# Finish stages rebuilt around an accumulating DMA, and their steps moved in the manual schedule to fit the 13 `dbl` slots

A Trainium2 kernel in Tile, reviewed for correctness before it was run.

## The reference

~~~python
import jax, jax.numpy as jnp
from jax import lax
import numpy as np
D_MODEL = 2048
BATCH = 1
SEQ = 2048
DEPTH = 1
DEC_BATCH = 8
DEC_SEQ = 8
PAST_LEN = 16384
PAGE_SIZE = 128
D_MIX = D_MODEL
LRU_WIDTH = D_MIX // 2
LRU_HEADS = 8
LRU_HEAD_DIM = LRU_WIDTH // LRU_HEADS
LRU_C = 8.0
CONV_WIDTH = 4
SGU_WIDTH = D_MIX - LRU_WIDTH
SGU_HEADS = 8
SGU_HEAD_DIM = SGU_WIDTH // SGU_HEADS
CHUNK = 128
PROJ_WIDTH = 2 * LRU_WIDTH + 3 * SGU_WIDTH
EPS = 1e-6
kernel_name = "hymba_rglru_chunk_sgu_decode_step"
def rms_norm(x, g):
    xf = x.astype(jnp.float32)
    y = xf * lax.rsqrt(jnp.mean(xf * xf, axis=-1, keepdims=True) + EPS)
    return (y * g.astype(jnp.float32)).astype(x.dtype)
def causal_depthwise_conv(xb, buf, w, b):
    T = xb.shape[1]
    xp = jnp.concatenate([buf.astype(xb.dtype), xb], axis=1)
    y = b + xp[:, 0:T] * w[0]
    for k in range(1, CONV_WIDTH):
        y = y + xp[:, k:k + T] * w[k]
    return y, xp[:, -(CONV_WIDTH - 1):]
def rg_lru(x, reset, h0, w_r, b_r, w_i, b_i, lam):
    N, T, W = x.shape
    xh = x.reshape(N, T, LRU_HEADS, LRU_HEAD_DIM)
    r = jax.nn.sigmoid(jnp.einsum('nthi,hij->nthj', xh, w_r) + b_r).reshape(N, T, W).astype(jnp.float32)
    i = jax.nn.sigmoid(jnp.einsum('nthi,hij->nthj', xh, w_i) + b_i).reshape(N, T, W).astype(jnp.float32)
    log_a = -LRU_C * r * jax.nn.softplus(-lam.astype(jnp.float32))
    a = jnp.exp(log_a)
    mult = jnp.sqrt(-jnp.expm1(2.0 * log_a))
    rs = reset[None, :, None]
    mult = jnp.where(rs, 1.0, mult)
    a = jnp.where(rs, 0.0, a)
    bterm = mult * i * x.astype(jnp.float32)
    bterm = bterm.at[:, 0].add(a[:, 0] * h0.astype(jnp.float32))
    def combine(c1, c2):
        a1, b1 = c1
        a2, b2 = c2
        return a1 * a2, a2 * b1 + b2
    _, h = lax.associative_scan(combine, (a, bterm), axis=1)
    return h.astype(x.dtype), h[:, -1].astype(h0.dtype)
def chunk_spatial_gating(u, v, w_s, b_s):
    N, T, W = u.shape
    L = min(T, CHUNK)
    n_chunks = T // L
    mask = jnp.tril(jnp.ones((L, L), dtype=bool))
    ws = jnp.where(mask[None], w_s[:, :L, :L], 0.0).astype(v.dtype)
    vc = v.reshape(N, n_chunks, L, SGU_HEADS, SGU_HEAD_DIM)
    s = jnp.einsum('hts,ncshd->ncthd', ws, vc) + b_s[:, :L].T[None, None, :, :, None]
    return u * s.reshape(N, T, W)
def mixer_layer(x, pos0, conv_buf, h0, pre_g, post_g, w_in, conv_w, conv_b,
                w_r, b_r, w_i, b_i, lam, sgu_g, w_s, b_s, w_out):
    T = x.shape[1]
    z = rms_norm(x, pre_g)
    proj = z @ w_in
    o1 = LRU_WIDTH
    o2 = o1 + LRU_WIDTH
    o3 = o2 + SGU_WIDTH
    o4 = o3 + SGU_WIDTH
    xr, gr, u, v, gs = (proj[..., :o1], proj[..., o1:o2], proj[..., o2:o3],
                        proj[..., o3:o4], proj[..., o4:])
    xc, new_buf = causal_depthwise_conv(xr, conv_buf, conv_w, conv_b)
    reset = (pos0 + jnp.arange(T)) == 0
    hr, h_last = rg_lru(xc, reset, h0, w_r, b_r, w_i, b_i, lam)
    br = hr * jax.nn.silu(gr)
    u = jax.nn.gelu(u)
    v = rms_norm(jax.nn.gelu(v), sgu_g)
    bs = chunk_spatial_gating(u, v, w_s, b_s) * jax.nn.silu(gs)
    out = jnp.concatenate([br, bs], axis=-1) @ w_out
    y = x + rms_norm(out, post_g)
    return y, new_buf, h_last, v
def setup_inputs(seed: int = 0) -> dict:
    key = jax.random.key(seed)
    ks = jax.random.split(key, 20)
    f32 = jnp.float32
    a_c = jax.random.uniform(ks[9], (DEPTH, LRU_WIDTH), f32, 0.9, 0.999)
    a = a_c ** (1.0 / LRU_C)
    lam = jnp.log(a) - jnp.log1p(-a)
    return {
        "x_prompt": jax.random.normal(ks[0], (BATCH, SEQ, D_MODEL), f32),
        "x_sample": jax.random.normal(ks[1], (DEC_BATCH, DEC_SEQ, D_MODEL), f32),
        "state_rglru_conv": jax.random.normal(ks[2], (DEPTH, DEC_BATCH, CONV_WIDTH - 1, LRU_WIDTH), f32),
        "state_rglru_h": 0.5 * jax.random.normal(ks[3], (DEPTH, DEC_BATCH, LRU_WIDTH), f32),
        "pre_norm_g": 1.0 + 0.02 * jax.random.normal(ks[4], (DEPTH, D_MODEL), f32),
        "post_norm_g": 1.0 + 0.02 * jax.random.normal(ks[5], (DEPTH, D_MODEL), f32),
        "w_in": jax.random.normal(ks[6], (DEPTH, D_MODEL, PROJ_WIDTH), f32) * D_MODEL ** -0.5,
        "conv_w": jax.random.normal(ks[7], (DEPTH, CONV_WIDTH, LRU_WIDTH), f32) * CONV_WIDTH ** -0.5,
        "conv_b": 0.01 * jax.random.normal(ks[8], (DEPTH, LRU_WIDTH), f32),
        "w_rgate": jax.random.normal(ks[10], (DEPTH, LRU_HEADS, LRU_HEAD_DIM, LRU_HEAD_DIM), f32) * LRU_HEAD_DIM ** -0.5,
        "b_rgate": 0.01 * jax.random.normal(ks[11], (DEPTH, LRU_HEADS, LRU_HEAD_DIM), f32),
        "w_igate": jax.random.normal(ks[12], (DEPTH, LRU_HEADS, LRU_HEAD_DIM, LRU_HEAD_DIM), f32) * LRU_HEAD_DIM ** -0.5,
        "b_igate": 0.01 * jax.random.normal(ks[13], (DEPTH, LRU_HEADS, LRU_HEAD_DIM), f32),
        "lru_lambda": lam,
        "sgu_norm_g": 1.0 + 0.02 * jax.random.normal(ks[14], (DEPTH, SGU_WIDTH), f32),
        "w_spatial": jax.random.normal(ks[15], (DEPTH, SGU_HEADS, CHUNK, CHUNK), f32) * CHUNK ** -0.5,
        "b_spatial": 1.0 + 0.02 * jax.random.normal(ks[16], (DEPTH, SGU_HEADS, CHUNK), f32),
        "w_out": jax.random.normal(ks[17], (DEPTH, D_MIX, D_MODEL), f32) * D_MIX ** -0.5,
    }
def reference(x_prompt, x_sample, state_rglru_conv, state_rglru_h, pre_norm_g, post_norm_g,
              w_in, conv_w, conv_b, w_rgate, b_rgate, w_igate, b_igate, lru_lambda,
              sgu_norm_g, w_spatial, b_spatial, w_out):
    yp = x_prompt
    ys = x_sample
    conv_p, h_p, conv_s, h_s, v_s = [], [], [], [], []
    for l in range(DEPTH):
        params = (pre_norm_g[l], post_norm_g[l], w_in[l], conv_w[l], conv_b[l],
                  w_rgate[l], b_rgate[l], w_igate[l], b_igate[l], lru_lambda[l],
                  sgu_norm_g[l], w_spatial[l], b_spatial[l], w_out[l])
        buf0 = jnp.zeros((yp.shape[0], CONV_WIDTH - 1, LRU_WIDTH), yp.dtype)
        hz = jnp.zeros((yp.shape[0], LRU_WIDTH), state_rglru_h.dtype)
        yp, cb_p, hl_p, _ = mixer_layer(yp, 0, buf0, hz, *params)
        ys, cb_s, hl_s, vs = mixer_layer(ys, PAST_LEN, state_rglru_conv[l], state_rglru_h[l], *params)
        conv_p.append(cb_p)
        h_p.append(hl_p)
        conv_s.append(cb_s)
        h_s.append(hl_s)
        v_s.append(vs)
    return (yp, ys, jnp.stack(conv_p), jnp.stack(h_p), jnp.stack(conv_s), jnp.stack(h_s), jnp.stack(v_s))
_drawn_inputs = setup_inputs
def setup_inputs(seed=0):
    import zlib
    import numpy as np
    out = dict(_drawn_inputs(seed))
    spreads = {}
    factors = {'post_norm_g': 10.944,
     'b_rgate': 22.653,
     'b_igate': 8.0,
     'sgu_norm_g': 8.181,
     'b_spatial': 14.913}
    for name, (base, spread) in spreads.items():
        noise = np.random.default_rng([zlib.crc32(name.encode()), seed]).standard_normal(out[name].shape)
        drawn = base * np.exp(spread * noise) if base else spread * noise
        out[name] = __import__('jax').numpy.asarray(drawn.astype(out[name].dtype))
    for name, factor in factors.items():
        out[name] = (out[name] * factor).astype(out[name].dtype)
    return out
~~~

## The kernel before

This version deadlocked:

~~~text
DeadlockException: Deadlock detected!
Tile wraw1_w_v_0_0_P3_10241 (needed by I-10242, InstDMACopy from kernel.py::145) is waiting for a slot of tag 'wraw' of pool 'wp' (bufs=3); all of that tag's slots are held by wraw1_w_v_0_1_B21_10156, wraw1_w_v_0_2_B21_10189, wraw1_w_v_0_3_B21_10214.
Tile fx0_3_10197 (needed by I-10199, InstDMACopy from kernel.py::513) is waiting for a slot of tag 'dbl' of pool 'dp' (bufs=13); all of that tag's slots are held by U1v_10054, fo0_2_10161, fo0_3_10196, fx0_0_10104, fx0_1_10139, fx0_2_10162, gr1_6_9751, i1_6_10193, r1_6_10135, xc1_0_8479, xc1_2_8972, xc1_4_9471, xc1_6_9970.
If the tiles on a line above must be live at the same time, raise bufs= for their tag or give some of them another tag.
  line 1148, in kernel: with tile.TileContext(nc) as tc:
~~~

Parts that the change does not touch are left out, as marked.

~~~python
from collections import defaultdict
from contextlib import ExitStack
import concourse.bass as bass
import concourse.tile as tile
from concourse import mybir
from concourse.masks import make_identity
from concourse._compat import with_exitstack
F32 = mybir.dt.float32
F32R = mybir.dt.float32r
AF = mybir.ActivationFunctionType
ALU = mybir.AluOpType
AX = mybir.AxisListType
P = 128
D = 2048
KT = D // P
NH = 8
EPS = 1e-6
PROMPT = 2048
NS = 8
LS = 8
SAMP = NS * LS
TP = 512
TH = TP // 2
NG = PROMPT // TP
# ... lines 25 to 27 left out
HALF = KT // 2
Q = 512
W = 1024
DW = 516
CUTS = [slice(0, 256), slice(256, 512), slice(512, 1024)]
HOIST = 50
SPREAD = (2, 5, 8, 11)
LOOK = 3
LOADS = 6
C_PRE, C_POST, C_CW, C_CB, C_BR, C_BI, C_LAM, C_SG = 0, 16, 32, 64, 72, 80, 88, 96
C_N = 104
PROD = ["B11", "P4", "P2", "B21", "P3", "P1", "B22"]
ACTS = ["A11", "A22", "E", "A12", "D3", "D1", "F"]
@with_exitstack
def hybrid_layer(ctx: ExitStack, tc: tile.TileContext, a):
    nc = tc.nc
    PSUM = bass.MemoryType.PSUM
    cp = ctx.enter_context(tc.tile_pool(name="cp", bufs=1))
    wp = ctx.enter_context(tc.tile_pool(name="wp", bufs=3))
    mp = ctx.enter_context(tc.tile_pool(name="mp", bufs=2))
    dp = ctx.enter_context(tc.tile_pool(name="dp", bufs=13))
    hp = ctx.enter_context(tc.tile_pool(name="hp", bufs=1, space=bass.MemoryType.DRAM))
    ps_g = ctx.enter_context(tc.tile_pool(name="ps_g", bufs=6, space=PSUM))
    ps_a = ctx.enter_context(tc.tile_pool(name="ps_a", bufs=2, space=PSUM))
    first = ExitStack()
    zp = first.enter_context(tc.tile_pool(name="zp", bufs=KT))
    gp = first.enter_context(tc.tile_pool(name="gp", bufs=1))
    bp = first.enter_context(tc.tile_pool(name="bp", bufs=14))
    def blk(name, dt=F32):
        return bp.tile([P, T0 + 3], dt, tag="blk", name=name)
    def dbl(name, dt=F32):
        return dp.tile([P, 2, DW], dt, tag="dbl", name=name)
    def flat(t, n):
        return t.rearrange("p a c -> p (a c)")[:, :n]
    def aux(name):
        return ps_a.tile([P, 512], F32, tag="ax", name=name)
    def bank(name):
        return ps_g.tile([P, 512], F32, tag="gm", name=name)
    cv = cp.tile([P, C_N], F32, name="cv")
    nc.sync.dma_start(cv, a["cvec"])
    ident = cp.tile([P, P], F32, name="ident")
    ones = cp.tile([P, P], F32, name="ones")
# ... lines 70 to 73 left out
    def load_consts():
        wst = cp.tile([P, NH, P], F32, name="wst")
# ... lines 76 to 78 left out
        wss = gp.tile([SAMP, NH, SAMP], F32, name="wss")
# ... lines 80 to 84 left out
        bsb = cp.tile([P, NH, P], F32, name="bsb")
        b = a["b_s"]
        later(nc.gpsimd.dma_start(bsb, bass.AP(tensor=b.tensor, offset=b.offset, ap=[[0, P], [P, NH], [1, P]])))
        st_c = gp.tile([P, NH, NS, 3], F32, name="st_c")
        later(nc.gpsimd.dma_start(st_c, a["st_conv"]))
        st_h = gp.tile([P, NH, NS], F32, name="st_h")
        later(nc.gpsimd.dma_start(st_h, a["st_h"]))
        return wst, wss, bsb, st_c, st_h
    def decay_rate():
        lam = cv[:, C_LAM:C_LAM + NH]
        t = [gp.tile([P, NH], F32, name=f"lm{i}") for i in range(5)]
# ... lines 96 to 107 left out
        pos = cp.tile([P, NH], F32, name="rate_p")
        neg = cp.tile([P, NH], F32, name="rate_n")
# ... lines 110 to 112 left out
    hcar = cp.tile([P, NH], F32, name="hcar")
    ccar = cp.tile([P, NH, 3], F32, name="ccar")
    ncs = gp.tile([P, NH, NS, 3], F32, name="ncs")
    nhs = gp.tile([P, NH, NS], F32, name="nhs")
    state = {}
    def rsqrt_small(ss, n, out, name):
        w = ss.shape[-1]
        s = mp.tile([P, 2, 8], F32, tag="rsm", name=f"rsm{name}")
# ... lines 121 to 139 left out
    def load_one(n):
        key, src = queue[n]
        src = src()
        raw = wp.tile([P, W], F32, tag="wraw", name="wraw" + "_".join(str(x) for x in key))
# ... lines 144 to 146 left out
    def hi_one(n):
        key = queue[n][0]
        raw = state["raw", key]
        h = wp.tile([P, W], F32R, tag="wh", name="wh" + "_".join(str(x) for x in key))
# ... lines 151 to 153 left out
    def lo_one(n):
        key = queue[n][0]
        raw, h = state.pop(("raw", key)), state.pop(("wh", key))
        l = wp.tile([P, W], F32R, tag="wl", name="wl" + "_".join(str(x) for x in key))
# ... lines 158 to 160 left out
    ONE = {"load": load_one, "hi": hi_one, "lo": lo_one}
# ... lines 162 to 174 left out
    IN_PAIRS = [(s * NH + h, s * NH + h + 1) for s in (0, 1, 2, 4) for h in range(0, NH, 2)]
# ... lines 176 to 185 left out
    def make_sums(unit):
# ... lines 187 to 192 left out
        def put(k, x):
            sums[unit, k] = hp.tile([P, W], F32, name=f"{k}_{nm}")
# ... lines 195 to 207 left out
    def row_rstd(acc, name):
        st = mp.tile([P, 5], F32, tag="rsS", name=f"rsS{name}")
        rt = mp.tile([P, 5], F32, tag="rsT", name=f"rsT{name}")
        rb = (mp if name[0] == "o" else gp).tile([P, T0], F32, tag=f"rsB{name}", name=f"rsB{name}", bufs=1)
# ... lines 212 to 248 left out
    def ztiles(name, k):
        return [zp.tile([P, T0], F32R, tag=f"z{c}", name=f"{name}{c}_{k}") for c in "hl"]
# ... lines 251 to 263 left out
    def z_do(k):
# ... lines 265 to 268 left out
        add_squares("xacc", k, x, "x0", k in SPREAD)
    def norm_a(kind):
        state["nrm", kind] = row_rstd(state.pop(f"{kind}acc"), f"{kind}0")
    def norm_b(kind):
        row_bcast(state.pop(("nrm", kind)), f"{kind}0")
    def cz_do(ks):
# ... lines 275 to 323 left out
    def scaled(job, dst):
        rb = state["rxB"]
        for p, o, n in cm_banks(job):
            nc.vector.tensor_mul(dst[:, o:o + n], p, rb[:, o:o + n])
    def conv(xr, xc, h):
        w = [col(C_CW + 8 * k, h) for k in range(4)]
        nc.scalar.activation(xc[:, :TP], xr[:, :TP], AF.Identity, bias=col(C_CB, h), scale=w[0])
        for k in range(1, 4):
            nc.vector.scalar_tensor_tensor(xc[:, :TP], xr[:, k:k + TP], w[k], xc[:, :TP],
                                           op0=ALU.mult, op1=ALU.add)
        nc.vector.tensor_copy(ccar[:, h, :], xr[:, TP:TP + 3])
    def on_xr(job):
# ... lines 336 to 338 left out
        scaled(job, xr[:, 3:])
        xc = blk(f"xc0_{h}")
        conv(xr, xc, h)
        w = [col(C_CW + 8 * k, h) for k in range(4)]
        xs = gp.tile([P, NS, LS + 3], F32, tag="xs", name=f"xsm{h}", bufs=2)
        later(nc.vector.tensor_copy(xs[:, :, :3], st_c[:, h]))
        nc.vector.tensor_copy(xs[:, :, 3:], xr[:, 3 + TP:3 + T0].rearrange("p (s l) -> p s l", s=NS))
        xcs = xc[:, TP:T0].rearrange("p (s l) -> p s l", s=NS)
        nc.scalar.activation(xcs, xs[:, :, :LS], AF.Identity, bias=col(C_CB, h), scale=w[0])
        for k in range(1, 4):
            nc.vector.scalar_tensor_tensor(xcs, xs[:, :, k:k + LS], w[k], xcs, op0=ALU.mult, op1=ALU.add)
        nc.vector.tensor_copy(ncs[:, h], xs[:, :, LS:LS + 3])
        state["xc", h] = xc
    def gate_weights(g, hp_):
        w2 = flat(dbl(f"wg{g}_{hp_}"), 4 * P)
        side.dma_start(w2.rearrange("p (h c) -> p h c", h=2),
                       a["w_g"][hp_:hp_ + 2].rearrange("h p a c -> p h (a c)"))
        state["gwraw", hp_] = w2
    def gate_weights_split(g, hp_):
        w2h = mp.tile([P, 4 * P], F32R, tag="wgateh", name=f"wgh{g}_{hp_}", bufs=1)
        w2l = mp.tile([P, 4 * P], F32R, tag="wgatel", name=f"wgl{g}_{hp_}", bufs=1)
        split(state.pop(("gwraw", hp_)), w2h, w2l)
        for i in range(2):
            state["gw", hp_ + i] = (w2h[:, 2 * i * P:2 * (i + 1) * P], w2l[:, 2 * i * P:2 * (i + 1) * P])
    def gate_in0(h):
        xc = state["xc", h]
        if h % 2 == 0:
            gate_weights(0, h)
            gate_weights_split(0, h)
        w2h, w2l = state.pop(("gw", h))
        xh, xl = blk(f"xch0_{h}", F32R)[:, :T0], blk(f"xcl0_{h}", F32R)[:, :T0]
        split(xc[:, :T0], xh, xl)
        state["gin", h] = (w2h, w2l, xh, xl)
    def gate_mm0(h):
        w2h, w2l, xh, xl = state.pop(("gin", h))
        for nm, w, b in (("r", 0, C_BR), ("i", 1, C_BI)):
            d = blk(f"{nm}0_{h}")
# ... lines 376 to 382 left out
    def on_silu(job):
        kind, j = job
        h = j - (NH if kind == "gr" else 4 * NH)
        s = blk(f"{kind}0_{h}")
        scaled(job, s)
        nc.scalar.activation(s[:, :T0], s[:, :T0], AF.Silu)
        state[kind, h] = s
    def lru0(hs):
        t = T0
        R, I, A, C, X = {}, {}, {}, {}, {}
        for h in hs:
            C[h] = state.pop(("xc", h))
            R[h], I[h], X[h] = state.pop(("r", h))[:, :t], state.pop(("i", h))[:, :t], C[h][:, :t]
            A[h] = blk(f"a0_{h}")[:, :t]
            nc.scalar.activation(A[h], R[h], AF.Exp, scale=neg[:, h:h + 1])
            nc.scalar.activation(R[h], R[h], AF.Tanh, scale=pos[:, h:h + 1])
        for h in hs:
            q = blk(f"q0_{h}")[:, :t]
            nc.scalar.activation(q, A[h], AF.Square)
            nc.vector.scalar_tensor_tensor(R[h], q, 1.0, R[h], op0=ALU.add, op1=ALU.mult)
            nc.gpsimd.tensor_mul(I[h], I[h], X[h])
        for h in hs:
            nc.scalar.activation(R[h], R[h], AF.Sqrt)
        for h in hs:
            nc.vector.memset(R[h][:, 0:1], 1.0)
# ... lines 408 to 411 left out
            tmp = mp.tile([P, NS], F32, tag="ah", name=f"ah{h}")
# ... lines 413 to 415 left out
            nc.vector.tensor_tensor_scan(X[h][:, :TP], A[h][:, :TP], I[h][:, :TP], 0.0,
                                         op0=ALU.mult, op1=ALU.add)
            nc.vector.tensor_copy(hcar[:, h:h + 1], X[h][:, TP - 1:TP])
            nc.vector.tensor_tensor_scan(X[h][:, TP:t], A[h][:, TP:t], I[h][:, TP:t], 0.0,
                                         op0=ALU.mult, op1=ALU.add)
            Xs = X[h][:, TP:t].rearrange("p (s l) -> p s l", s=NS)
            nc.vector.tensor_copy(nhs[:, h, :], Xs[:, :, LS - 1])
            nc.vector.tensor_mul(X[h], X[h], state.pop(("gr", h))[:, :t])
            sp = hp.tile([P, T0], F32, name=f"cat0_{h}")
            side.dma_start(sp, X[h])
            state["spill", h] = sp
    def on_v0(job):
        _, b = job
        if b == 0:
            state["vss"] = mp.tile([P, 5, 2], F32, tag="vss", name="vss0")
# ... lines 431 to 443 left out
    def norm_v0():
        ss = state["vss"]
        sv = mp.tile([P, 5], F32, tag="vsv", name="vsv0")
        rv = mp.tile([P, 5], F32, tag="vrv", name="vrv0")
# ... lines 448 to 460 left out
    def on_u0(job):
# ... lines 462 to 465 left out
        nc.scalar.activation(u[:, :T0], u[:, :T0], AF.Gelu_apprx_tanh)
        nc.gpsimd.tensor_mul(u[:, :T0], u[:, :T0], state.pop(("gs", h))[:, :T0])
        state["u", h] = u
    def spatial_pe(h, tag):
# ... lines 470 to 475 left out
    def spatial_dve(h, p, s):
        b = bsb[:, h:h + 1, :].to_broadcast([P, TP // P, P])
        nc.vector.scalar_tensor_tensor(s.rearrange("p (c t) -> p c t", t=P),
                                       p.rearrange("p (c t) -> p c t", t=P), col(C_SG, h), b,
                                       op0=ALU.mult, op1=ALU.add)
    def spatial0(h):
        t = T0
# ... lines 483 to 489 left out
        nc.vector.scalar_tensor_tensor(s[:, TP:t].rearrange("p (s l) -> p s l", s=NS),
                                       p2[:, :SAMP].rearrange("p (s l) -> p s l", s=NS),
                                       col(C_SG, h), b2, op0=ALU.mult, op1=ALU.add)
        u = state.pop(("u", h))
        nc.vector.tensor_mul(u[:, :t], u[:, :t], s[:, :t])
        if h < 6:
            sp = hp.tile([P, T0], F32, name=f"cat0_{NH + h}")
            side.dma_start(sp, u[:, :t])
            state["spill", NH + h] = sp
        else:
            state["cat", NH + h] = u
    def on_out0(job):
        _, j = job
        o = blk(f"o0_{j}") if j < 11 else flat(dbl(f"o0_{j}"), T0)
        for p, of, n in cm_banks(job):
            nc.vector.tensor_copy(o[:, of:of + n], p)
        add_squares("oacc", j, o[:, :T0], "o0")
        sp = hp.tile([P, T0], F32, name=f"o0_{j}")
        side.dma_start(sp, o[:, :T0])
        state["o0", j] = sp
    def finish0_load(j):
        o, x = flat(dbl(f"fo0_{j}"), T0), flat(dbl(f"fx0_{j}"), T0)
        side.dma_start(o, state.pop(("o0", j)))
        side.dma_start(x, a["x0"][j])
        state["fin", j] = o, x
    def finish0(j):
        o, x = state["fin", j]
        nc.vector.scalar_tensor_tensor(o, o, col(C_POST, j), state["roB"], op0=ALU.mult, op1=ALU.mult)
        nc.vector.tensor_add(x, o, x)
    def finish0_store(j):
        o, x = state.pop(("fin", j))
        side.dma_start(a["y0"][j], x)
    def stat_load(g, n):
        c, b = divmod(n, 2)
        x = flat(dbl(f"xs{g}_{c}_{b}"), W)
        side.dma_start(x, a[f"xt{g}"][c * P:(c + 1) * P, b * W:(b + 1) * W])
        state["xs", g, n] = x
    def stat_sum(g, n):
        c, b = divmod(n, 2)
        if n == 0:
            state["xss", g] = mp.tile([P, 4, 2], F32, tag="xss", name=f"xss{g}")
        x = state.pop(("xs", g, n))
        nc.scalar.activation(x, x, AF.Square, accum_out=state["xss", g][:, c, b:b + 1])
    def stat_rstd(g):
        sv = mp.tile([P, 4], F32, tag="xsv", name=f"xsv{g}")
        rt = mp.tile([P, 4], F32, tag="xrt", name=f"xrt{g}")
        nc.vector.reduce_sum(sv, state["xss", g], axis=AX.X)
        rsqrt_small(sv, D, rt, f"x{g}")
        state["xd", g] = d = dbl(f"xd{g}")
        id4 = ident.unsqueeze(1).to_broadcast([P, TP // P, P])
        nc.vector.tensor_mul(d[:, 0, :TP].rearrange("p (c t) -> p c t", t=P), id4,
                             rt.unsqueeze(2).to_broadcast([P, TP // P, P]))
    def stat_spread(g):
        state["xp", g] = p = aux(f"nsx{g}")
        nc.tensor.matmul(p, ones, state["xd", g][:, 0, :TP], start=True, stop=True)
    def stat_take(g):
        state["rB", g] = rb = state.pop(("xd", g))[:, 1, :TP]
        nc.vector.tensor_copy(rb, state.pop(("xp", g)))
    def z_raw(g, j):
        x = dbl(f"xr{g}_{j}")
        side.dma_start(x[:, :, :TP], a[f"x{g}"][2 * j:2 * j + 2].rearrange("k p t -> p k t"))
        state["R", g, j] = x
    def z_norm(g, j, rows=(0, 1)):
        x = state["R", g, j]
        for i in rows:
            nc.vector.scalar_tensor_tensor(x[:, i, :TP], x[:, i, :TP], col(C_PRE, 2 * j + i), state["rB", g],
                                           op0=ALU.mult, op1=ALU.mult)
# ... lines 557 to 562 left out
    PLACE = {"A11": "A11", "A22": "A22", "E": "A22", "A12": "A12", "D3": "A21", "D1": "A11", "F": "A12"}
# ... lines 564 to 573 left out
    def z_hi(key, c, j):
        nm = "".join(str(x) for x in key)
        t = (zhi if c in ("A11", "A22") else zlo).tile([P, 2, 2, TH], F32R, tag=f"z{c}", name=f"{nm}{c}_{j}")
# ... lines 577 to 604 left out
    BANK = {"B11": "a", "P4": "e", "P2": "b", "B21": "a", "P3": "c", "P1": "d", "B22": "d"}
    def evac(r, bk, tmp, put):
# ... lines 607 to 616 left out
        elif k == "P1":
            put(1, 1, bk["d"], tmp["W"], ALU.add)
        elif k == "B22":
            put(1, 0, bk["d"], tmp["U"], ALU.add)
    steps2 = []
    early, tasks, late = defaultdict(list), defaultdict(list), defaultdict(list)
    def at2(s, f, *args):
        tasks[s].append((f, *args))
    def quad(g, name, unit_pairs, put):
        bks, tmp = {}, {}
# ... lines 627 to 636 left out
        for r, k in enumerate(PROD):
            for p, u in enumerate(unit_pairs):
                key = (g, *u, k)
                steps2.append((mm, r, p, key))
            early[len(steps2)].append((take_product, r))
    def wide(g, name, kind, q, put):
        bks, tmp = {}, {}
# ... lines 644 to 655 left out
        for r, k in enumerate(PROD):
            for u in range(4):
                steps2.append((mm, r, u, (g, kind, q, u, k)))
            for i in range(2):
                early[len(steps2) + i].append((take_product, r, i))
    def take(dst, ps, other, op, func=None):
        if op is None:
# ... lines 663 to 667 left out
    def put_xg(g, hp_):
        def put(n, half, ps, other, op):
# ... lines 670 to 674 left out
            sl = slice(half * TH, (half + 1) * TH)
            o = (lambda i: None) if other is None else (lambda i: other[:, i * TH:(i + 1) * TH])
            take(xr[:, n, 3 + half * TH:3 + (half + 1) * TH], ps[:, :TH], o(0), op)
            take(gr[:, n, sl], ps[:, TH:], o(1), op)
        return put
    def conv_first(g, hp_, i):
        if i == 0:
            state["xc", g, hp_] = dbl(f"xc{g}_{hp_}")
        xr, xc = state["xr", g, hp_][:, i], state["xc", g, hp_][:, i]
        nc.scalar.activation(xc[:, :TP], xr[:, :TP], AF.Identity, bias=col(C_CB, hp_ + i), scale=col(C_CW, hp_ + i))
    def conv_tap(g, hp_, i, k):
        xr, xc = state["xr", g, hp_][:, i], state["xc", g, hp_][:, i]
        nc.vector.scalar_tensor_tensor(xc[:, :TP], xr[:, k:k + TP], col(C_CW + 8 * k, hp_ + i), xc[:, :TP],
                                       op0=ALU.mult, op1=ALU.add)
        if i == 1 and k == 3:
            nc.vector.tensor_copy(ccar[:, hp_:hp_ + 2, :], state.pop(("xr", g, hp_))[:, :, TP:TP + 3])
    def act(key, func):
        t = state[key][:, :, :TP]
        nc.scalar.activation(t, t, func)
    def gate_hi(g, hp_):
        xh = dbl(f"xch{g}_{hp_}", F32R)
        nc.scalar.activation(xh[:, :, :TP], state["xc", g, hp_][:, :, :TP], AF.Copy)
        state["xh", g, hp_] = xh
    def gate_lo(g, hp_):
        xl = dbl(f"xcl{g}_{hp_}", F32R)
        nc.vector.tensor_sub(xl[:, :, :TP], state["xc", g, hp_][:, :, :TP],
                             state["xh", g, hp_][:, :, :TP].bitcast(F32))
        state["xl", g, hp_] = xl
# ... lines 703 to 710 left out
    def gate_sig(g, hp_, w):
        nm, b = (("r", C_BR), ("i", C_BI))[w]
        t = state[nm, g, hp_] = dbl(f"{nm}{g}_{hp_}")
        for i in range(2):
            nc.scalar.activation(t[:, i, :TP], state.pop(("gp", i)), AF.Sigmoid, bias=col(b, hp_ + i))
    def lru_tanh(g, hp_):
        R, t = state["r", g, hp_], dbl(f"t{g}_{hp_}")
# ... lines 718 to 720 left out
    def lru_exp(g, hp_):
        R = state["r", g, hp_]
        for i in range(2):
            nc.scalar.activation(R[:, i, :TP], R[:, i, :TP], AF.Exp, scale=neg[:, hp_ + i:hp_ + i + 1])
    def lru_sq(g, hp_):
        q = state["q", g, hp_] = dbl(f"q{g}_{hp_}")
        nc.scalar.activation(q[:, :, :TP], state["r", g, hp_][:, :, :TP], AF.Square)
    def lru_mult(g, hp_):
        t = state["t", g, hp_][:, :, :TP]
        nc.vector.scalar_tensor_tensor(t, state.pop(("q", g, hp_))[:, :, :TP], 1.0, t, op0=ALU.add, op1=ALU.mult)
    def mul(dst, src):
        d = state[dst][:, :, :TP]
        nc.vector.tensor_mul(d, d, state[src][:, :, :TP])
    def lru_scan(g, hp_, i):
        h = hp_ + i
        X = state["xc", g, hp_]
        nc.vector.tensor_tensor_scan(X[:, i, :TP], state["r", g, hp_][:, i, :TP], state["i", g, hp_][:, i, :TP],
                                     hcar[:, h:h + 1], op0=ALU.mult, op1=ALU.add)
        nc.vector.tensor_copy(hcar[:, h:h + 1], X[:, i, TP - 1:TP])
    def lru_end(g, hp_):
        mul(("xc", g, hp_), ("gr", g, hp_))
        state["C", g, hp_ // 2] = state["xc", g, hp_]
    def put_v(g):
        fresh = {}
        def put(n, half, i, ps, other, op, tmp):
            if ("vss", g) not in state:
                state["vss", g] = mp.tile([P, 4, 2], F32, tag="vss", name=f"vss{g}")
            if n == 0:
                if (half, 0) not in fresh:
                    fresh[half, 0] = dbl(f"vn{g}_{half}")
                t = fresh[half, 0]
            else:
                t = tmp["U" if half == 0 else "W"]
            c = 2 * half + i
            v = t[:, i, :Q]
            take(v, ps, other, op, AF.Gelu_apprx_tanh)
            state["vn", c, n] = v
            s = mp.tile([P, Q], F32, tag="junk", name=f"vq{g}_{c}_{n}", bufs=1)
            nc.scalar.activation(s, v, AF.Square, accum_out=state["vss", g][:, c, n:n + 1])
        return put
    def norm_v(g):
        sv = mp.tile([P, 4], F32, tag="vsv", name=f"vsv{g}")
        rv = state["rv", g] = mp.tile([P, 4], F32, tag="vrv", name=f"vrv{g}")
# ... lines 764 to 769 left out
    def put_ug(g, hp_):
        def put(n, half, ps, other, op):
# ... lines 772 to 774 left out
            sl = slice(half * TH, (half + 1) * TH)
            o = (lambda i: None) if other is None else (lambda i: other[:, i * TH:(i + 1) * TH])
            take(u[:, n, sl], ps[:, :TH], o(0), op)
            take(gs[:, n, sl], ps[:, TH:], o(1), op)
# ... lines 779 to 785 left out
    def end_u(g, hp_):
        mul(("u", g, hp_), ("gs", g, hp_))
        state["C", g, 4 + hp_ // 2] = state["u", g, hp_]
    def put_o(g, q):
        fresh = {}
        def put(n, half, i, ps, other, op, tmp):
            if ("oss", g) not in state:
                state["oss", g] = mp.tile([P, 4, 4], F32, tag="oss", name=f"oss{g}")
            if n == 0:
                if half not in fresh:
                    fresh[half] = dbl(f"o{g}_{q}_{half}")
                t = fresh[half]
            else:
                t = tmp["U" if half == 0 else "W"]
            c, qq = 2 * half + i, 2 * q + n
            o = t[:, i, :Q]
            take(o, ps, other, op)
            s = mp.tile([P, Q], F32, tag="junk", name=f"oq{g}_{c}_{qq}", bufs=1)
            nc.scalar.activation(s, o, AF.Square, accum_out=state["oss", g][:, c, qq:qq + 1])
            if g == NG - 1:
                state["o", g, c, qq] = o
            elif i == 1:
                sp = hp.tile([P, 2, Q], F32, name=f"o{g}_{qq}_{half}")
                side.dma_start(sp, t[:, :, :Q])
                state["osp", g, half, qq] = sp
        return put
    def out_rstd(g):
        sv = mp.tile([P, 4], F32, tag="osv", name=f"osv{g}")
        state["ors", g] = mp.tile([P, 4], F32, tag="ors", name=f"ors{g}")
        nc.vector.reduce_sum(sv, state["oss", g], axis=AX.X)
        rsqrt_small(sv, D, state["ors", g], f"o{g}")
    def load_gq(g, qq):
        gq = mp.tile([P, Q], F32, tag="gq", name=f"gq{g}_{qq}", bufs=1)
        pg = a["post_g"]
        side.dma_start(gq, bass.AP(tensor=pg.tensor, offset=pg.offset + qq * Q, ap=[[0, P], [1, Q]]))
        state["gq"] = gq
    def rows(name, g, half, qq):
        return a[f"{name}{g}"][half * TH:(half + 1) * TH, qq * Q:(qq + 1) * Q].rearrange("(b p) c -> p b c", p=P)
    def finish_load(g, half, qq):
        if half == 0:
            load_gq(g, qq)
        o = dbl(f"fo{g}_{half}_{qq}")
        side.dma_start(o[:, :, :Q], state.pop(("osp", g, half, qq)))
        x = dbl(f"fx{g}_{half}_{qq}")
        side.dma_start(x[:, :, :Q], rows("xt", g, half, qq))
        state["fin", g, half, qq] = o, x
    def finish_scale(g, half, qq):
        o, x = state["fin", g, half, qq]
        for i in range(2):
            c = 2 * half + i
            nc.vector.scalar_tensor_tensor(o[:, i, :Q], o[:, i, :Q], state["ors", g][:, c:c + 1], state["gq"],
                                           op0=ALU.mult, op1=ALU.mult)
    def finish_add(g, half, qq):
        o, x = state["fin", g, half, qq]
        nc.vector.tensor_add(x[:, :, :Q], x[:, :, :Q], o[:, :, :Q])
    def finish_store(g, half, qq):
        o, x = state.pop(("fin", g, half, qq))
        side.dma_start(rows("y", g, half, qq), x[:, :, :Q])
    def last_finish(g, c, qq):
        o = state["o", g, c, qq]
        x = dbl(f"lx{g}_{c}_{qq}")[:, 0, :Q]
        nc.sync.dma_start(x, a[f"xt{g}"][c * P:(c + 1) * P, qq * Q:(qq + 1) * Q])
        nc.vector.scalar_tensor_tensor(o, o, state["ors", g][:, c:c + 1], state["gq"], op0=ALU.mult, op1=ALU.mult)
        nc.vector.tensor_add(x, x, o)
        nc.sync.dma_start(a[f"y{g}"][c * P:(c + 1) * P, qq * Q:(qq + 1) * Q], x)
    jobs = []
    for hp_ in range(0, NH, 2):
        jobs += [("xr", hp_), ("xr", hp_ + 1), ("gr", NH + hp_), ("gr", NH + hp_ + 1)]
    jobs += [("v", 0), ("v", 1)]
    for h in range(0, NH, 2):
        jobs += [("gs", 4 * NH + h), ("gs", 4 * NH + h + 1), ("u", 2 * NH + h), ("u", 2 * NH + h + 1)]
    jobs += [("out", j) for j in range(KT)]
    steps = []
    for job in jobs:
        kind, j = job
        pcs = [(job, i) for i in range(KT // 2 if is_v(job) else 2)]
        if job == ("xr", 0):
            other = ("xr", 1)
            steps += [[pcs[0], (other, 0)], [pcs[1]], [(other, 1)]]
        elif job == ("xr", 1):
            continue
        else:
            steps += [[p] for p in pcs]
    for s in steps:
        for job, i in s:
            kind, j = job
            if is_v(job):
                src = lambda j=j, i=i: tm_src("w_v", j, i)
            else:
                src = lambda w="w_out" if kind == "out" else "w_in", j=j, i=i: cm_src(w, j, i)
            queue.append(((0, *job, i), src))
    XG = [[("c", h, 0), ("c", NH + h, 0)] for h in range(0, NH, 2)]
    UG = [[("c", 2 * NH + h, 0), ("c", 4 * NH + h, 0)] for h in range(0, NH, 2)]
    for g in range(1, NG):
        def add_quad(us):
            for k in PROD:
                for u in us:
                    queue.append(((g, *u, k), prod_src(u, k)))
        def add_wide(kind, q):
            for k in PROD:
                for u in range(4):
                    queue.append(((g, kind, q, u, k), prod_src((kind, q, u), k)))
        for us in XG:
            add_quad(us)
# ... lines 890 to 897 left out
    plan = {job: [(handlers[job[0]], job)] for job in jobs}
    def at(job, f, *args):
        plan[job].append((f, *args))
    f0, f1, f2 = jobs[:3]
    plan[f0], plan[f1] = [], []
    plan[f2] = [(norm_a, "x")]
    mid[jobs[3]] = [(norm_b, "x")] + [(handlers[f[0]], f) for f in (f0, f1, f2)] + [(gate_in0, 0), (gate_in0, 1)]
    for hp_ in range(0, NH, 2):
        i = jobs.index(("gr", NH + hp_ + 1))
        if hp_ == 0:
            i += 1
        else:
            at(jobs[i - 1], gate_in0, hp_)
            at(jobs[i - 1], gate_in0, hp_ + 1)
# ... lines 912 to 932 left out
    warm = cp.tile([P, 1], F32, name="warm")
    nc.scalar.activation(warm, ones[:, :1], AF.Copy)
    prep_to(1)
    for k in range(KT):
        for n in (1, 2) if k == 0 else range(k + 2, min(k + 3, KT)):
            z_load(n)
        z_do(k)
# ... lines 940 to 944 left out
    for step in steps:
# ... lines 946 to 948 left out
        for job, i in step:
            if i == 0:
                for f, *args in mid.get(job, []):
                    f(*args)
            if i == (KT // 2 - 1 if is_v(job) else 1):
                for f, *args in plan[job]:
                    f(*args)
    nc.gpsimd.dma_start(a["o_cs"], ncs)
    nc.gpsimd.dma_start(a["o_hs"], nhs)
    first.close()
    zlo = ctx.enter_context(tc.tile_pool(name="zlo", bufs=4, reuse_waits="tile"))
    zhi = ctx.enter_context(tc.tile_pool(name="zhi", bufs=4, reuse_waits="tile"))
    for c in ACTS:
        for j in range(4):
            for f in (pre,) if c == "D3" else ():
                f(("R", 1), c, j)
            if c == "E":
# ... lines 966 to 972 left out
        at2(s + 1, z_lo, key, c, j)
    for g in range(1, NG):
        G = len(steps2)
        V, U, O, R2 = G + 56, G + 84, G + 140, G + 168
        for n, us in enumerate(XG):
            quad(g, f"xg{n}", us, put_xg(g, 2 * n))
            e, k = len(steps2), (g, 2 * n)
            at2(e - 10, gate_weights, *k)
            at2(e - 5, gate_weights_split, *k)
            at2(e, conv_first, *k, 0)
            at2(e + 1, conv_first, *k, 1)
            for m in range(6):
                at2(e + 1 + m // 2, conv_tap, *k, m // 3, 1 + m % 3)
            at2(e + 4, gate_hi, *k)
            at2(e + 5, gate_lo, *k)
            at2(e + 6, act, ("gr", *k), AF.Silu)
            late[e + 6].append((gate_mm, *k, 0))
            at2(e + 7, gate_sig, *k, 0)
            late[e + 8].append((gate_mm, *k, 1))
            at2(e + 9, gate_sig, *k, 1)
            at2(e + 10, lru_tanh, *k)
            at2(e + 11, mul, ("i", *k), ("xc", *k))
            at2(e + 11, lru_exp, *k)
            at2(e + 12, lru_sq, *k)
            at2(e + 13, lru_mult, *k)
            at2(e + 14, act, ("t", *k), AF.Sqrt)
            at2(e + 18, mul, ("i", *k), ("t", *k))
            at2(e + 20, lru_scan, *k, 0)
            at2(e + 21, lru_scan, *k, 1)
            at2(e + 22, lru_end, *k)
        wide(g, "v", "w_v", 0, put_v(g))
        for n in range(8):
            if g == 1:
                for j in (2 * n, 2 * n + 1):
                    at2(V + 6 + j, finish0_load, j)
                    at2(V + 10 + j, finish0, j)
                    at2(V + 11 + j, finish0_store, j)
            else:
                k = (g - 1, n % 2, n // 2)
                at2(V + 6 + 2 * n, finish_load, *k)
                at2(V + 10 + 2 * n, finish_scale, *k)
                at2(V + 11 + 2 * n, finish_add, *k)
                at2(V + 12 + 2 * n, finish_store, *k)
        at2(U + 2, norm_v, g)
        at2(U + 3, scale_v, g, 0)
        at2(U + 5, scale_v, g, 1)
        for n, us in enumerate(UG):
            quad(g, f"ug{n}", us, put_ug(g, 2 * n))
            e, k = len(steps2), (g, 2 * n)
            for i in range(2):
                late[e - 10 + 2 * i].append((spatial_prod, *k, i))
                at2(e - 9 + 2 * i, spatial_take, *k, i)
            at2(e + 1, act, ("u", *k), AF.Gelu_apprx_tanh)
            at2(e + 2, mul, ("u", *k), ("s", *k))
            at2(e + 3, act, ("gs", *k), AF.Silu)
            at2(e + 4, end_u, *k)
        B, key = O - 14, ("C", g)
        for j in range(4):
            combine(key, "A11", j, B + 3 + j)
        for j, s in enumerate((B + 7, B + 7, B + 8, O + 5)):
            combine(key, "A22", j, s)
        for j, s in enumerate((B + 9, B + 11, B + 13, O + 2)):
            at2(s - 1, pre, key, "D3", j)
        for j, s in enumerate((B + 9, B + 11, B + 13, O + 6)):
# ... lines 1037 to 1050 left out
        if g + 1 < NG:
            for n in range(8):
                at2(O + 2 + 3 * n // 2, stat_load, g + 1, n)
                at2(O + 5 + 3 * n // 2, stat_sum, g + 1, n)
            at2(O + 18, stat_rstd, g + 1)
            late[O + 19].append((stat_spread, g + 1))
            at2(O + 20, stat_take, g + 1)
            for j in range(8):
                at2(O + 18 + j, z_raw, g + 1, j)
                for i in range(2):
                    at2(O + 22 + 2 * j + i, z_norm, g + 1, j, (i,))
            key = ("R", g + 1)
            for j in range(4):
                combine(key, "A11", j, R2 + 2 + j)
                combine(key, "A22", j, R2 + 8 + j)
                at2(R2 + 10 + j, pre, key, "D3", j)
                at2(R2 + 12 + j, pre, key, "E", j)
                combine(key, "E", j, R2 + 13 + j)
                combine(key, "A12", j, R2 + 16 + j)
                at2(R2 + 18 + j, pre, key, "D1", j)
                combine(key, "D3", j, R2 + 19 + j)
                combine(key, "D1", j, R2 + 22 + j)
                at2(R2 + 22 + j, pre, key, "F", j)
                combine(key, "F", j, R2 + 26 + j)
    late[8].append((norm_a, "o"))
    late[12].append((norm_b, "o"))
    base = pos_of[steps2[0][3]]
    with tc.manual_schedule():
        for s in range(len(steps2) + 4):
            upto("load", base + s + LOADS)
            upto("hi", base + s + LOOK)
            for f, *args in early[s] + tasks[s]:
                f(*args)
            upto("lo", base + s + LOOK)
            if s < len(steps2):
                f, *args = steps2[s]
                f(*args)
            for f, *args in late[s]:
                f(*args)
    g = NG - 1
    for qq in (0, 1, 2, 3):
        load_gq(g, qq)
        for c in range(4):
            last_finish(g, c, qq)
    nc.gpsimd.dma_start(a["o_cp"], ccar)
    nc.gpsimd.dma_start(a["o_hp"], hcar)
def _layout(inp):
# ... lines 1098 to 1102 left out
    for g in range(NG):
        xg = xpr[g * TP:(g + 1) * TP]
        if g == 0:
            xg = np.concatenate([xg, xs], axis=0)
        else:
            ins[f"xt{g}"] = np.ascontiguousarray(xg)
        ins[f"x{g}"] = np.ascontiguousarray(xg.T.reshape(KT, P, xg.shape[0]))
    def wblk(w):
        n = w.shape[1] // P
        return np.ascontiguousarray(w.reshape(KT, P, n, P).transpose(2, 1, 0, 3))
    ins["w_in"] = wblk(f["w_in"][0])
    ins["w_out"] = wblk(f["w_out"][0])
    def wrow(w):
        n = w.shape[1] // Q
        return np.ascontiguousarray(w.reshape(KT // 2, 2, P, n, Q).transpose(3, 0, 2, 1, 4))
    ins["w_v"] = wrow(f["w_in"][0][:, 3 * NH * P:4 * NH * P])
    ins["w_or"] = wrow(f["w_out"][0])
# ... lines 1120 to 1127 left out
    ins["w_ss"] = np.ascontiguousarray(np.tile(ins["w_sT"][:LS, :, :LS], (NS, 1, NS)))
# ... lines 1129 to 1134 left out
def kernel(**inputs):
# ... lines 1136 to 1141 left out
    for k, v in ins.items():
        a[k] = nc.dram_tensor(k, v.shape, mybir.dt.from_np(v.dtype), kind="ExternalInput").ap()
    outs = {f"y{g}": (TP, D) if g else (KT, P, T0) for g in range(NG)}
    outs.update(o_cp=(P, NH, 3), o_hp=(P, NH), o_cs=(P, NH, NS, 3), o_hs=(P, NH, NS), o_v=(SAMP, NH * P))
    for k, s in outs.items():
        a[k] = nc.dram_tensor(k, s, F32, kind="ExternalOutput").ap()
    with tile.TileContext(nc) as tc:
        hybrid_layer(tc, a)
    r = run_bass_kernel_spmd(nc, [ins], core_ids=[0]).results[0]
    y0 = r["y0"].reshape(D, T0).T
    yp = np.concatenate([y0[:TP]] + [r[f"y{g}"] for g in range(1, NG)], axis=0)[None]
    ysm = y0[TP:].reshape(NS, LS, D)
    cpr = r["o_cp"].transpose(2, 1, 0).reshape(1, 1, 3, NH * P)
    hpr = r["o_hp"].transpose(1, 0).reshape(1, 1, NH * P)
# ... lines 1156 to 1160 left out
~~~

## The change

The build stopped because tag `dbl` (13 slots) ran out while each finish step held both an output tile and a residual tile. The change keeps only the output tile: DVE scales it in place, an accumulating DMA adds the residual from DRAM, and a plain DMA stores it. Ten of the sixteen group-0 finishes move into the first XG quads and the rest are spread over the v product. Later groups' finishes start at `G + 3`, and the last quad's LRU chain is shortened so that its tiles are freed sooner.

~~~diff
--- before.py
+++ after.py
@@ -507,19 +507,17 @@
         sp = hp.tile([P, T0], F32, name=f"o0_{j}")
         side.dma_start(sp, o[:, :T0])
         state["o0", j] = sp
     def finish0_load(j):
-        o, x = flat(dbl(f"fo0_{j}"), T0), flat(dbl(f"fx0_{j}"), T0)
+        o = state["fin", j] = flat(dbl(f"fo0_{j}"), T0)
         side.dma_start(o, state.pop(("o0", j)))
-        side.dma_start(x, a["x0"][j])
-        state["fin", j] = o, x
-    def finish0(j):
-        o, x = state["fin", j]
+    def finish0_scale(j):
+        o = state["fin", j]
         nc.vector.scalar_tensor_tensor(o, o, col(C_POST, j), state["roB"], op0=ALU.mult, op1=ALU.mult)
-        nc.vector.tensor_add(x, o, x)
+    def finish0_add(j):
+        side.dma_start(state["fin", j], a["x0"][j], accum_op=ALU.add)
     def finish0_store(j):
-        o, x = state.pop(("fin", j))
-        side.dma_start(a["y0"][j], x)
+        side.dma_start(a["y0"][j], state.pop(("fin", j)))
     def stat_load(g, n):
         c, b = divmod(n, 2)
         x = flat(dbl(f"xs{g}_{c}_{b}"), W)
         side.dma_start(x, a[f"xt{g}"][c * P:(c + 1) * P, b * W:(b + 1) * W])
@@ -823,25 +821,20 @@
         return a[f"{name}{g}"][half * TH:(half + 1) * TH, qq * Q:(qq + 1) * Q].rearrange("(b p) c -> p b c", p=P)
     def finish_load(g, half, qq):
         if half == 0:
             load_gq(g, qq)
-        o = dbl(f"fo{g}_{half}_{qq}")
+        o = state["fin", g, half, qq] = dbl(f"fo{g}_{half}_{qq}")
         side.dma_start(o[:, :, :Q], state.pop(("osp", g, half, qq)))
-        x = dbl(f"fx{g}_{half}_{qq}")
-        side.dma_start(x[:, :, :Q], rows("xt", g, half, qq))
-        state["fin", g, half, qq] = o, x
     def finish_scale(g, half, qq):
-        o, x = state["fin", g, half, qq]
+        o = state["fin", g, half, qq]
         for i in range(2):
             c = 2 * half + i
             nc.vector.scalar_tensor_tensor(o[:, i, :Q], o[:, i, :Q], state["ors", g][:, c:c + 1], state["gq"],
                                            op0=ALU.mult, op1=ALU.mult)
     def finish_add(g, half, qq):
-        o, x = state["fin", g, half, qq]
-        nc.vector.tensor_add(x[:, :, :Q], x[:, :, :Q], o[:, :, :Q])
+        side.dma_start(state["fin", g, half, qq][:, :, :Q], rows("xt", g, half, qq), accum_op=ALU.add)
     def finish_store(g, half, qq):
-        o, x = state.pop(("fin", g, half, qq))
-        side.dma_start(rows("y", g, half, qq), x[:, :, :Q])
+        side.dma_start(rows("y", g, half, qq), state.pop(("fin", g, half, qq))[:, :, :Q])
     def last_finish(g, c, qq):
         o = state["o", g, c, qq]
         x = dbl(f"lx{g}_{c}_{qq}")[:, 0, :Q]
         nc.sync.dma_start(x, a[f"xt{g}"][c * P:(c + 1) * P, qq * Q:(qq + 1) * Q])
@@ -990,30 +983,29 @@
             at2(e + 7, gate_sig, *k, 0)
             late[e + 8].append((gate_mm, *k, 1))
             at2(e + 9, gate_sig, *k, 1)
             at2(e + 10, lru_tanh, *k)
-            at2(e + 11, mul, ("i", *k), ("xc", *k))
-            at2(e + 11, lru_exp, *k)
-            at2(e + 12, lru_sq, *k)
-            at2(e + 13, lru_mult, *k)
-            at2(e + 14, act, ("t", *k), AF.Sqrt)
-            at2(e + 18, mul, ("i", *k), ("t", *k))
-            at2(e + 20, lru_scan, *k, 0)
-            at2(e + 21, lru_scan, *k, 1)
-            at2(e + 22, lru_end, *k)
+            ts = (11, 11, 12, 13, 14, 18, 20, 21, 22) if n < 3 else (10, 11, 11, 12, 13, 14, 15, 16, 17)
+            for t, (f, *args) in zip(ts, ((mul, ("i", *k), ("xc", *k)), (lru_exp, *k), (lru_sq, *k), (lru_mult, *k),
+                                          (act, ("t", *k), AF.Sqrt), (mul, ("i", *k), ("t", *k)),
+                                          (lru_scan, *k, 0), (lru_scan, *k, 1), (lru_end, *k))):
+                at2(e + t, f, *args)
         wide(g, "v", "w_v", 0, put_v(g))
-        for n in range(8):
-            if g == 1:
-                for j in (2 * n, 2 * n + 1):
-                    at2(V + 6 + j, finish0_load, j)
-                    at2(V + 10 + j, finish0, j)
-                    at2(V + 11 + j, finish0_store, j)
-            else:
-                k = (g - 1, n % 2, n // 2)
-                at2(V + 6 + 2 * n, finish_load, *k)
-                at2(V + 10 + 2 * n, finish_scale, *k)
-                at2(V + 11 + 2 * n, finish_add, *k)
-                at2(V + 12 + 2 * n, finish_store, *k)
+        if g == 1:
+            for j in range(KT):
+                t = 4 + 3 * j // 2 if j < 10 else V + 11 + 2 * (j - 10)
+                at2(t, finish0_load, j)
+                t = max(t + 3, 9)
+                at2(t, finish0_scale, j)
+                at2(t + 1, finish0_add, j)
+                at2(t + 4, finish0_store, j)
+        else:
+            for n in range(8):
+                t, k = G + 3 + 3 * n // 2, (g - 1, n % 2, n // 2)
+                at2(t, finish_load, *k)
+                at2(t + 3, finish_scale, *k)
+                at2(t + 4, finish_add, *k)
+                at2(t + 7, finish_store, *k)
         at2(U + 2, norm_v, g)
         at2(U + 3, scale_v, g, 0)
         at2(U + 5, scale_v, g, 1)
         for n, us in enumerate(UG):
@@ -1071,10 +1063,10 @@
                 combine(key, "D3", j, R2 + 19 + j)
                 combine(key, "D1", j, R2 + 22 + j)
                 at2(R2 + 22 + j, pre, key, "F", j)
                 combine(key, "F", j, R2 + 26 + j)
-    late[8].append((norm_a, "o"))
-    late[12].append((norm_b, "o"))
+    late[4].append((norm_a, "o"))
+    late[7].append((norm_b, "o"))
     base = pos_of[steps2[0][3]]
     with tc.manual_schedule():
         for s in range(len(steps2) + 4):
             upto("load", base + s + LOADS)
~~~

## The check

The check is the build for the chip, then a run in the instruction-level simulator with its race detector on. The run must end, and the outputs must be finite and agree with the reference within bounds. The ways it can end:

A. it passes
B. a data race: two accesses to the same memory (SBUF, PSUM or DRAM) that nothing orders, a PSUM bank conflict among them
C. a semaphore race: a wait that different increments can meet, or an increment or clear that is not ordered with a wait and can change what the wait sees
D. deadlock or hang: instructions wait on each other for ever, whether the build finds the cycle, the simulator stops, or the run times out
E. NaN or inf turns up in an output or on the way
F. wrong values: finite, but they differ from the reference by more than the check allows
G. a read of memory that was never written or still holds another tile's data, or an access out of bounds
H. the build refuses the kernel: no space, an operand or instruction that the hardware rules do not allow, or a check of the builder such as low-precision accumulation
I. the chip stops the program with an error

## The review, before the run

**Slots of `dbl`, g = 1 (G = 0, V = 56, U = 84).** Quad ends are e = 14, 28, 42, 56. These counts assume that the quads' own temporaries are not `dbl` tiles.
- The old stop is reproduced at step 65. U1v, gr, r, i and four xc make 8, and the fo/fx pairs fill the other 5.
- Early finishes: fo0 lives over steps 4–13, fo1 5–13, fo2 7–14, and so on to fo9 17–24. At step 13 there are at most 7 of them plus xr and gr. At step 22 there are fo8 and fo9 plus gr, xc, xh, xl, wg, r and the next xr and gr, which is 10.
- V region: fo10..fo15 live over 67–74, 69–76, … 77–84. At step 72 the worst case is gr, r, i, four xc, U, vn0 and three fo, which is 12. At step 77 it is four xc, four v tiles and four fo, which is 12.
- U region, unchanged: at step 120 there are four xc, two v, u0, u1, u2, gs2 and s2, which is 11. No finish tile remains after step 84.

**Slots, g ≥ 2.** The `R` tiles have their last reads around G + 2. Finish tiles start at G + 3 and at most 6 are live at once, beside wg, xr and gr. This fits. The O phase also appears to fit, but some of its lines are not shown.

**Accumulating DMA.** `accum_op=ALU.add` goes through `side`. The Trainium skill's DMA page allows accumulate only on the GpSimd path. The definition of `side` is not shown. The old deadlock listed its DMA and the weight load as both waiting, so it is not the weight queue. GpSimd is likely.

**Ordering on the fo tile.** The sequence is load, DVE scale, accumulate, store, all on one tile, so Tile orders each pair. Each element is named once per DMA. Shapes match: `[P, T0]` for group 0 and `[P, 2, Q]` for later groups.

**Early reads of statistics.** `norm_b` for "o" runs in `late[7]` and the first `finish0_scale` is at step 9. `out_rstd` must fall within three steps of the end of the products, because the last group's loop runs only to `len(steps2) + 4`. It therefore precedes `finish_scale` at G + 6. The last `osp` entry is made at G + 1, before the first pop at G + 3.

**LRU for n = 3.** tanh e+10, exp and square e+11, mult e+12, sqrt e+13, mul e+14, scans e+15 and e+16, end e+17. The dependency order is kept.

**The gain tile `gq`: least trusted.** `load_gq` overwrites one shared entry, `state["gq"] = gq`, whenever `finish_load` has `half == 0`. `finish_scale` picks up whatever `state["gq"]` holds at its own step. With `k = (g - 1, n % 2, n // 2)` and `t = G + 3 + 3 * n // 2`, relative to G:
- gq loads: qq0 at 3, qq1 at 6, qq2 at 9, qq3 at 12.
- scales: n = 0..7 at 6, 7, 9, 10, 12, 13, 15, 16.

At step 6, n = 0 scales first (its task was appended earlier), and then n = 2's load replaces the entry with qq1. At step 7, n = 1 (half 1, qq 0) multiplies by the gain of qq 1. Likewise n = 3 uses qq 2 and n = 5 uses qq 3. Only n = 7 is right among the odd ones. Tile sees consistent accesses to the wrong tile, so no race or deadlock reports it. The old spacing (load every 2 steps, scale 4 later) had the same flaw, but that build never ran.

**Size of the error.** `post_norm_g` is 10.944·(1 + 0.02·N). Two unrelated gains differ by about 0.31 rms, or 2.8 %, on a normalised term of rms 1. This hits tokens 256–511 of groups 1 and 2, columns 0–1535: 786432 of 4194304 elements of `yp`. The high/low float32r splitting suggests bounds much tighter than that.

Group 0 uses `col(C_POST, j)`, and the last group reloads `gq` before each qq, so both are correct.

Chances: A 7 %, B 2 %, C 1 %, D 10 %, E 1 %, F 70 %, G 1 %, H 7 %, I 1 %.
Forecast: F.

## The result

The version gave wrong values.

~~~text
output 0 (1, 2048, 2048): relative error 5.008e-01 (under 2e-2 is asked for); farthest at (0, 975, 1420): 24.563432693481445 for -47.88298797607422
output 1 (8, 8, 2048): relative error 8.834e-07 (under 2e-2 is asked for); farthest at (0, 4, 1695): 0.8005936145782471 for 0.8005373477935791
output 2 (1, 1, 3, 1024): relative error 6.204e-07 (under 2e-2 is asked for); farthest at (0, 0, 2, 962): 1.1425838470458984 for 1.1425812244415283
output 3 (1, 1, 1024): relative error 8.917e-02 (under 2e-2 is asked for); farthest at (0, 0, 590): 4.461916446685791 for 3.3897182941436768
output 4 (1, 8, 3, 1024): relative error 4.543e-07 (under 2e-2 is asked for); farthest at (0, 5, 2, 964): 2.3408477306365967 for 2.340850353240967
output 5 (1, 8, 1024): relative error 1.018e-06 (under 2e-2 is asked for); farthest at (0, 3, 764): -1.9162192344665527 for -1.9162250757217407
output 6 (1, 8, 8, 1024): relative error 5.340e-07 (under 2e-2 is asked for); farthest at (0, 1, 5, 1015): 24.08917808532715 for 24.0892391204834
~~~

## The repair

A later version passed the same check. Against the failing version:

~~~diff
--- before.py
+++ after.py
@@ -649,19 +649,19 @@
                 tmp["U"] = dbl(f"U{g}{name}")
             elif i == 0 and PROD[r] == "P3":
                 tmp["W"] = dbl(f"W{g}{name}")
             evac(r, {x: y[i] for x, y in bks.items()}, {x: y[:, i, :TP] for x, y in tmp.items()},
                  lambda n, half, ps, other, op: put(n, half, i, ps, other, op, tmp))
         for r, k in enumerate(PROD):
             for u in range(4):
                 steps2.append((mm, r, u, (g, kind, q, u, k)))
             for i in range(2):
-                early[len(steps2) + i].append((take_product, r, i))
+                early[len(steps2) + (i if k != "P1" else 0)].append((take_product, r, i))
     def take(dst, ps, other, op, func=None):
         if op is None:
             nc.scalar.activation(dst, ps, func or AF.Copy)
             return
         nc.vector.tensor_tensor(dst, ps, other, op=op)
         if func is not None:
             nc.scalar.activation(dst, dst, func)
     def put_xg(g, hp_):
         def put(n, half, ps, other, op):
@@ -947,20 +947,18 @@
                 for f, *args in plan[job]:
                     f(*args)
     nc.gpsimd.dma_start(a["o_cs"], ncs)
     nc.gpsimd.dma_start(a["o_hs"], nhs)
     first.close()
     zlo = ctx.enter_context(tc.tile_pool(name="zlo", bufs=4, reuse_waits="tile"))
     zhi = ctx.enter_context(tc.tile_pool(name="zhi", bufs=4, reuse_waits="tile"))
     for c in ACTS:
         for j in range(4):
-            for f in (pre,) if c == "D3" else ():
-                f(("R", 1), c, j)
             if c == "E":
                 pre(("R", 1), "D3", j)
             if c in ("E", "D1", "F"):
                 pre(("R", 1), c, j)
             z_hi(("R", 1), c, j)
             z_lo(("R", 1), c, j)
     def combine(key, c, j, s):
         at2(s, z_hi, key, c, j)
         at2(s + 1, z_lo, key, c, j)
~~~

## Which parts matter

Each of these was run through the same check:

- only the part of the repair at lines 658 to 658 (from `early[len(steps2) + i].append((take_product, r, i))`) of the failing version: gave wrong values, as before
- only the part of the repair at lines 956 to 957 (from `for f in (pre,) if c == "D3" else ():`) of the failing version: gave wrong values ("output 0 (1, 2048, 2048): relative error 2.232e-01 (under 2e-2 is asked for); farthest at (0, 1000, 1923): -19.8756160736084 for 30.227149963378906 / output 1 (8, 8, 2048): relative error 8.834e-07 (under 2e-2 is asked for); farthest at (0, 4, 1695): 0.8005936145782471 for 0.8005373477935791 / output 2 (1, 1, 3, 1024): relative error 6.204e-07 (under 2e-2 is asked for); farthest at (0, 0, 2, 962): 1.1425838470458984 for 1.1425812244415283")

## Why

The build now completes, so the change removed the slot deadlock. Two faults then show. Both lie in lines that the change did not touch and that the deadlock had kept from running.

**First fault: D3 is formed twice for group 1.** The loop over `ACTS` visits c = "E" before "D3". At "E" it runs `pre(("R", 1), "D3", j)` and then the `pre` for E. At "D3" the line `for f in (pre,) if c == "D3" else ():` runs `pre` for D3 again.

`PLACE` maps D3 to A21 and E to A22, so these sums appear to be formed in place. On the second call A21 already holds D3 and A22 already holds E. `z_hi` and `z_lo` then split a block that is not D3, and the product paired with it (P3, by position in `PROD` and `ACTS`) is wrong. The body of `pre` is left out, so the wrong value itself is inferred.

Every quad and the v product of group 1 (tokens 512–1023) use that block. Later groups call `pre` for D3 once per j, at `R2 + 10 + j`. The wrong `xr` of group 1 reaches `hcar`, which explains output 3 at 8.917e-02. `ccar` is rewritten by every group, which explains why output 2 is clean.

**Second fault: `wide` reads a bank one step too late.** `early[len(steps2) + i].append((take_product, r, i))` puts row block 0 at step e and row block 1 at e + 1. At each step the loop runs `early[s]` and then the matmul `steps2[s]`. For P1, step e is the first B22 matmul, and `BANK` maps both P1 and B22 to "d".

So at e + 1, `put(1, 1, bk["d"], tmp["W"], ALU.add)` for i = 1 reads bank d after a quarter of B22 has gone into it. This assumes that each `u` step writes both row blocks; that code is left out. Whether B22 adds or overwrites there, the value is wrong.

The harm falls on n = 1, half = 1, i = 1, so c = 3 and odd `qq`. Since `wide` also makes v, rows with c = 3 of groups 1 to 3 suffer. No other neighbouring pair in `PROD` shares a bank, and `quad` takes its product at step e itself.

**The runs.** With only the duplicate `pre` removed, the error of output 0 falls from 5.008e-01 to 2.232e-01 and is farthest at (0, 1000, 1923). Token 1000 is row 488 of group 1, so c = 3, and column 1923 is `qq` 3, so n = 1. That is the block of the second fault. With only the P1 line changed the values stay wrong. With both changed the check passes, so both lines are needed and each cures its own fault.

**The finish code.** The repair leaves the accumulating DMAs and their schedule alone. It also leaves the `gq` pairing: at G + 7 the scale for half 1, `qq` 0 still uses the gain of `qq` 1. By arithmetic the gains differ by about 0.31 rms on 786432 of 4194304 elements, against an output of about 11 rms. That is about 1.2e-2 as a ratio of norms, under the 2e-2 asked for.

The printed errors are not the largest difference over the largest reference value: 72.446/0.5008 is 144.7 and 50.103/0.2232 is 224.5, two quotients for one reference. A ratio of norms fits but is not proved. Correcting the `gq` pairing was not run. The message of the second part run stops at output 2, so whether output 3 recovered there is not shown.

## On a chip

Yes: both faults lie in the program's own order and arithmetic, so a chip would give wrong numbers too. The Trainium skill's PSUM page says that hardware allows a synchronised read of a partial sum in the middle of an accumulation group, so nothing would object to the late read of bank d. No chip run is shown.

## The review in hindsight

The letter F was right, but the cause named was not the one that failed the check. The `gq` mismatch can be read in the code and survives the repair, yet the repaired version passes.

The step that went wrong is "The high/low float32r splitting suggests bounds much tighter than that." The bound was not known, and 2.8 % on 18.75 % of the elements was never turned into an error over the whole output, which is about 1.2 %.

The review went through slots and finish steps and did not check the evacuation of the products. The line `early[len(steps2) + i].append((take_product, r, i))`, the `BANK` entries `"P1": "d"` and `"B22": "d"`, the order in `PROD`, and the loop running `early[s]` before `steps2[s]` were all printed. They show block 1 of P1 read after a B22 matmul has been issued. The bodies of `mm` and `take_product` in `wide` were left out, and with them whether one step fills both row blocks.

For the duplicate D3, the line at c == "D3" was printed, but its partner under `if c == "E":` was left out, as was the body of `pre`. No blame falls there.

## What to carry to other kernels

When a change first gets a kernel past a deadlock, review the unchanged code as well, because it may never have run. Where two products write the same columns of a PSUM bank, check that every read of the first is issued before the first matmul of the second; here a read put off by one step was still ordered by Tile, so it gave wrong values and no race. Count the calls of each update that appears to work in place, since a second call works on its own result. Before blaming a small error, turn it into the measure of the whole output: here a real mismatch of about 2.8 % on part of the output was present in the version that passed.
